# Rewrite of the average-pooling kernel from scheduled tiles to direct instructions, with a runtime loop and hand-placed semaphores

A Trainium2 kernel in Tile, reviewed for correctness before it was run.

## The reference

~~~python
import numpy as np
def setup_inputs():
    return {
        "x": np.random.randn(64, 256, 8192).astype(np.float32),
        "kernel_size": 4,
        "stride": 4,
    }
def reference(x: np.ndarray, kernel_size: int, stride: int) -> np.ndarray:
    batch, channels, length = x.shape
    out_len = (length - kernel_size) // stride + 1
    output = np.zeros((batch, channels, out_len), dtype=np.float32)
    for i in range(out_len):
        start = i * stride
        output[:, :, i] = np.mean(x[:, :, start : start + kernel_size], axis=2)
    return output
import numpy as _np_drawn
_drawn = setup_inputs
def setup_inputs():
    _np_drawn.random.seed(22242034)
    return _drawn()
~~~

## The kernel before

This version passed the check below.

~~~python
from contextlib import ExitStack
import concourse.bass as bass
import concourse.tile as tile
from concourse import mybir
from concourse._compat import with_exitstack
FULL = 16384
PAIR = 2
SINGLE = 8
TAIL = (8192, 4608, 3584)
@with_exitstack
def kernel_body(
    ctx: ExitStack,
    tc: tile.TileContext,
    x: bass.AP,
    kernel_size: bass.AP,
    stride: bass.AP,
    out: bass.AP,
):
    nc = tc.nc
    K, S = int(kernel_size), int(stride)
    assert K == S == 4
    B, C, L = x.shape
    assert L % K == 0
    P = nc.NUM_PARTITIONS
    dt = x.dtype
    add, mult = mybir.AluOpType.add, mybir.AluOpType.mult
    xf = x.rearrange("b c l -> (b c l)")
    of = out.rearrange("b c l -> (b c l)")
    blocks = B * C * L // P // FULL
    assert blocks * P * FULL == B * C * L and sum(TAIL) == FULL and blocks % PAIR == 0
    M = FULL // K
    pin = ctx.enter_context(tc.tile_pool(name="xin", bufs=2))
    pout = ctx.enter_context(tc.tile_pool(name="res", bufs=2))
    def load(xt, a, w):
        src = xf[P * a : P * (a + w)].rearrange("(p m) -> p m", p=P)
        nc.sync.dma_start(out=xt, in_=src)
    def store(engine, o, a, n, m):
        dst = of[P * a : P * (a + n * m)].rearrange("(b p m) -> p b m", b=n, p=P)
        engine.dma_start(out=dst, in_=o.rearrange("p (b m) -> p b m", b=n))
    def sums(xt, o):
        w = xt.shape[1]
        nc.vector.tensor_tensor(out=xt[:, : w // 2], in0=xt[:, ::2], in1=xt[:, 1::2], op=add)
        nc.vector.tensor_tensor(
            out=o, in0=xt[:, : w // 2 : 2], in1=xt[:, 1 : w // 2 : 2], op=add
        )
    xs = {}
    end = blocks - 2
    xe = xf[P * end * FULL :].rearrange("(p m) -> p m", p=P)
    oe = of[P * end * M :].rearrange("(p m) -> p m", p=P)
    edges = [FULL + sum(TAIL[:i]) for i in range(len(TAIL) + 1)]
    pieces = list(zip(edges[:-1], edges[1:]))
    def fetch(i):
        xt = xs[i] = pin.tile([P, FULL], dt, name="xt")
        if i < end:
            load(xt[:, :], i * FULL, FULL)
        elif i == end:
            nc.sync.dma_start(out=xt[:, :], in_=xe[:, :FULL])
        else:
            for a, b in pieces:
                nc.sync.dma_start(out=xt[:, a - FULL : b - FULL], in_=xe[:, a:b])
    fetch(0)
    fetch(1)
    for i in range(blocks - 1):
        k = i % PAIR
        if k == 0:
            ot = pout.tile([P, PAIR * M], dt, name="ot")
        sums(xs.pop(i)[:, :], ot[:, k * M : (k + 1) * M])
        if i + 2 < blocks:
            fetch(i + 2)
        if i == end:
            nc.scalar.mul(ot[:, :M], ot[:, :M], 1.0 / K)
        elif k == PAIR - 1 or i < SINGLE:
            n = 1 if i < SINGLE else PAIR
            o = ot[:, (k + 1 - n) * M : (k + 1) * M]
            nc.scalar.mul(o, o, 1.0 / K)
            store(nc.scalar, o, (i + 1 - n) * M, n, M)
    xt = xs.pop(blocks - 1)
    for a, b in pieces:
        o = ot[:, a // K : b // K]
        sums(xt[:, a - FULL : b - FULL], o)
        if b == 2 * FULL:
            nc.vector.tensor_scalar(out=o, in0=o, scalar1=1.0 / K, scalar2=None, op0=mult)
        else:
            nc.scalar.mul(o, o, 1.0 / K)
        if a == FULL:
            nc.sync.dma_start(out=oe[:, : b // K], in_=ot[:, : b // K])
        else:
            nc.scalar.dma_start(out=oe[:, a // K : b // K], in_=o)
_INS = ['x', 'kernel_size', 'stride']
_OUTS = [((64, 256, 2048), 'float32')]
_NUMBERS = {'kernel_size': 4, 'stride': 4}
def kernel(**inputs):
    import numpy as _np
    import concourse.bacc as _bacc
    import concourse.tile as _tile
    from concourse import mybir as _mybir
    from concourse.bass_utils import run_bass_kernel_spmd as _run
    nc = _bacc.Bacc("TRN2", target_bir_lowering=False, num_devices=1)
    arrays, args = {}, []
    for name in _INS:
        if name in _NUMBERS:
            args.append(_NUMBERS[name])
            continue
        a = _np.ascontiguousarray(inputs[name])
        if a.dtype.kind in "iu":
            a = a.astype(_np.int64)
        arrays[f"in_{name}_dram"] = a
        args.append(nc.dram_tensor(f"in_{name}_dram", a.shape, _mybir.dt.from_np(a.dtype), kind="ExternalInput").ap())
    for i, (shape, dtype) in enumerate(_OUTS):
        dt = _mybir.dt.from_np(_np.dtype(dtype))
        args.append(nc.dram_tensor(f"out_{i}_dram", shape, dt, kind="ExternalOutput").ap())
    with _tile.TileContext(nc) as tc:
        kernel_body(tc, *args)
    r = _run(nc, [arrays], core_ids=[0])
    got = tuple(r.results[0][f"out_{i}_dram"] for i in range(len(_OUTS)))
    return got[0]
~~~

## The change

The kernel averages each group of four neighbouring floats, streaming 64 blocks of [128, 16384] through two input buffers and two paired output buffers. The rewrite ends the tile scheduling early and issues instructions directly, so that 60 blocks run in a compact loop of 15 trips of four blocks on SP, DVE and Activation alone. Every wait subtracts what it waited for, so each semaphore keeps its meaning from trip to trip. One `tensor_reduce` per block replaces the two adds in the steady state, and the last block is loaded and stored in pieces to shorten the tail.

~~~diff
--- before.py
+++ after.py
@@ -4,9 +4,9 @@
 from concourse import mybir
 from concourse._compat import with_exitstack
 FULL = 16384
 PAIR = 2
-SINGLE = 8
+ROUND = 2 * PAIR
 TAIL = (8192, 4608, 3584)
 @with_exitstack
 def kernel_body(
     ctx: ExitStack,
@@ -23,70 +23,92 @@
     assert L % K == 0
     P = nc.NUM_PARTITIONS
     dt = x.dtype
     add, mult = mybir.AluOpType.add, mybir.AluOpType.mult
-    xf = x.rearrange("b c l -> (b c l)")
-    of = out.rearrange("b c l -> (b c l)")
+    tc.close()
+    tc.compile()
+    M = FULL // K
     blocks = B * C * L // P // FULL
-    assert blocks * P * FULL == B * C * L and sum(TAIL) == FULL and blocks % PAIR == 0
-    M = FULL // K
-    pin = ctx.enter_context(tc.tile_pool(name="xin", bufs=2))
-    pout = ctx.enter_context(tc.tile_pool(name="res", bufs=2))
-    def load(xt, a, w):
-        src = xf[P * a : P * (a + w)].rearrange("(p m) -> p m", p=P)
-        nc.sync.dma_start(out=xt, in_=src)
-    def store(engine, o, a, n, m):
-        dst = of[P * a : P * (a + n * m)].rearrange("(b p m) -> p b m", b=n, p=P)
-        engine.dma_start(out=dst, in_=o.rearrange("p (b m) -> p b m", b=n))
-    def sums(xt, o):
-        w = xt.shape[1]
-        nc.vector.tensor_tensor(out=xt[:, : w // 2], in0=xt[:, ::2], in1=xt[:, 1::2], op=add)
+    loop = blocks - ROUND
+    assert blocks * P * FULL == B * C * L and blocks % ROUND == 0 and sum(TAIL) == FULL
+    xb = x.rearrange("b c l -> (b c l)").rearrange("(n p m) -> n p m", p=P, m=FULL)
+    ob = out.rearrange("b c l -> (b c l)").rearrange("(n p m) -> p n m", p=P, m=M)
+    xt0 = ctx.enter_context(nc.sbuf_tensor([P, FULL], dt))
+    xt1 = ctx.enter_context(nc.sbuf_tensor([P, FULL], dt))
+    ot0 = ctx.enter_context(nc.sbuf_tensor([P, PAIR * M], dt))
+    ot1 = ctx.enter_context(nc.sbuf_tensor([P, PAIR * M], dt))
+    xt, ot = [xt0, xt1], [ot0, ot1]
+    full = [nc.alloc_semaphore(f"full{k}") for k in range(2)]
+    piece = [nc.alloc_semaphore(f"piece{k}") for k in range(len(TAIL))]
+    free = nc.alloc_semaphore("free")
+    scaled = nc.alloc_semaphore("scaled")
+    scaled_last = nc.alloc_semaphore("scaled_last")
+    stored = [nc.alloc_semaphore(f"stored{k}") for k in range(2)]
+    def take(engine, sem, n):
+        engine.wait_ge(sem, n).then_inc(sem, -n)
+    def load(i, k):
+        nc.sync.dma_start(out=xt[k][:, :], in_=xb[i]).then_inc(full[k], 16)
+    def scale(o, done):
+        nc.vector.drain()
+        means = nc.vector.tensor_scalar(out=o, in0=o, scalar1=1.0 / K, scalar2=None, op0=mult)
+        means.then_inc(done, 1)
+    def pair(i, q, ahead):
+        for k in range(PAIR):
+            take(nc.vector, full[k], 16)
+            if k == 0:
+                take(nc.vector, stored[q], 16)
+            nc.vector.tensor_reduce(
+                out=ot[q][:, k * M : (k + 1) * M],
+                in_=xt[k][:, :].rearrange("p (m k) -> p m k", k=K),
+                op=add,
+                axis=mybir.AxisListType.X,
+            ).then_inc(free, 1)
+            take(nc.sync, free, 1)
+            ahead(k)
+        scale(ot[q][:, :], scaled)
+        take(nc.scalar, scaled, 1)
+        o = ot[q][:, :].rearrange("p (n m) -> p n m", n=PAIR)
+        nc.scalar.dma_start(out=ob[:, bass.ds(i, PAIR), :], in_=o).then_inc(stored[q], 16)
+    def sums(t, o, loaded):
+        w = t.shape[1]
+        take(nc.vector, loaded, 16)
+        nc.vector.tensor_tensor(out=t[:, : w // 2], in0=t[:, ::2], in1=t[:, 1::2], op=add)
+        nc.vector.drain()
         nc.vector.tensor_tensor(
-            out=o, in0=xt[:, : w // 2 : 2], in1=xt[:, 1 : w // 2 : 2], op=add
+            out=o, in0=t[:, : w // 2 : 2], in1=t[:, 1 : w // 2 : 2], op=add
         )
-    xs = {}
-    end = blocks - 2
-    xe = xf[P * end * FULL :].rearrange("(p m) -> p m", p=P)
-    oe = of[P * end * M :].rearrange("(p m) -> p m", p=P)
-    edges = [FULL + sum(TAIL[:i]) for i in range(len(TAIL) + 1)]
+    for k in range(2):
+        load(k, k)
+        nc.scalar.sem_inc(stored[k], 16)
+    edges = [sum(TAIL[:i]) for i in range(len(TAIL) + 1)]
     pieces = list(zip(edges[:-1], edges[1:]))
-    def fetch(i):
-        xt = xs[i] = pin.tile([P, FULL], dt, name="xt")
-        if i < end:
-            load(xt[:, :], i * FULL, FULL)
-        elif i == end:
-            nc.sync.dma_start(out=xt[:, :], in_=xe[:, :FULL])
+    xe, oe = xb[blocks - 1], ob[:, blocks - 1, :]
+    def ahead_of_last(k):
+        if k == 0:
+            load(blocks - 2, 0)
         else:
-            for a, b in pieces:
-                nc.sync.dma_start(out=xt[:, a - FULL : b - FULL], in_=xe[:, a:b])
-    fetch(0)
-    fetch(1)
-    for i in range(blocks - 1):
-        k = i % PAIR
-        if k == 0:
-            ot = pout.tile([P, PAIR * M], dt, name="ot")
-        sums(xs.pop(i)[:, :], ot[:, k * M : (k + 1) * M])
-        if i + 2 < blocks:
-            fetch(i + 2)
-        if i == end:
-            nc.scalar.mul(ot[:, :M], ot[:, :M], 1.0 / K)
-        elif k == PAIR - 1 or i < SINGLE:
-            n = 1 if i < SINGLE else PAIR
-            o = ot[:, (k + 1 - n) * M : (k + 1) * M]
-            nc.scalar.mul(o, o, 1.0 / K)
-            store(nc.scalar, o, (i + 1 - n) * M, n, M)
-    xt = xs.pop(blocks - 1)
-    for a, b in pieces:
-        o = ot[:, a // K : b // K]
-        sums(xt[:, a - FULL : b - FULL], o)
-        if b == 2 * FULL:
-            nc.vector.tensor_scalar(out=o, in0=o, scalar1=1.0 / K, scalar2=None, op0=mult)
-        else:
-            nc.scalar.mul(o, o, 1.0 / K)
-        if a == FULL:
-            nc.sync.dma_start(out=oe[:, : b // K], in_=ot[:, : b // K])
-        else:
-            nc.scalar.dma_start(out=oe[:, a // K : b // K], in_=o)
+            for sem, (a, b) in zip(piece, pieces):
+                nc.sync.dma_start(out=xt[1][:, a:b], in_=xe[:, a:b]).then_inc(sem, 16)
+    engines = (mybir.EngineType.SP, mybir.EngineType.DVE, mybir.EngineType.Activation)
+    with nc.Fori(0, loop // ROUND, 1, engines=engines) as r:
+        for q in range(2):
+            i = r * ROUND + q * PAIR
+            pair(i, q, lambda k: load(i + (PAIR + k), k))
+    pair(loop, 0, ahead_of_last)
+    take(nc.vector, stored[1], 16)
+    o = ot[1][:, :M]
+    sums(xt[0][:, :], o, full[0])
+    scale(o, scaled_last)
+    take(nc.sync, scaled_last, 1)
+    nc.sync.dma_start(out=ob[:, blocks - 2, :], in_=o).then_inc(stored[1], 16)
+    for sem, (a, b) in zip(piece, pieces):
+        o = ot[1][:, M + a // K : M + b // K]
+        sums(xt[1][:, a:b], o, sem)
+        scale(o, scaled)
+        take(nc.scalar, scaled, 1)
+        nc.scalar.dma_start(out=oe[:, a // K : b // K], in_=o).then_inc(stored[1], 16)
+    take(nc.sync, stored[0], 16)
+    take(nc.sync, stored[1], 16 * (1 + len(TAIL)))
 _INS = ['x', 'kernel_size', 'stride']
 _OUTS = [((64, 256, 2048), 'float32')]
 _NUMBERS = {'kernel_size': 4, 'stride': 4}
 def kernel(**inputs):
~~~

## The check

The check is the build for the chip, then a run in the instruction-level simulator with its race detector on. The run must end, and the outputs must be finite and agree with the reference within bounds. The ways it can end:

A. it passes
B. a data race: two accesses to the same memory (SBUF, PSUM or DRAM) that nothing orders, a PSUM bank conflict among them
C. a semaphore race: a wait that different increments can meet, or an increment or clear that is not ordered with a wait and can change what the wait sees
D. deadlock or hang: instructions wait on each other for ever, whether the build finds the cycle, the simulator stops, or the run times out
E. NaN or inf turns up in an output or on the way
F. wrong values: finite, but they differ from the reference by more than the check allows
G. a read of memory that was never written or still holds another tile's data, or an access out of bounds
H. the build refuses the kernel: no space, an operand or instruction that the hardware rules do not allow, or a check of the builder such as low-precision accumulation
I. the chip stops the program with an error

## The review, before the run

**Input buffers.** SP's load DMA writes `xt[k]` and signals `full[k]`; DVE reads it after `take(nc.vector, full[k], 16)`. The reduce carries `.then_inc(free, 1)`, and SP issues the next load only after `take(nc.sync, free, 1)`. Overwrite after read is therefore ordered. DVE's subtraction of 16 precedes the reduce that permits the next load, so one DMA at a time counts on each `full[k]`.

**Output buffers.** DVE writes `ot[q]` after `take(nc.vector, stored[q], 16)`. Activation stores it after `take(nc.scalar, scaled, 1)`. `nc.scalar.sem_inc(stored[k], 16)` supplies the credit for first use. The reduce-to-scale dependency on DVE is covered by `nc.vector.drain()`. The Trainium skill's VectorE page says program order does not protect a same-engine read after write, so these drains are needed. They stand before every dependent operation, including between the two adds of `sums`.

**Counts.**
- `full[0]`: 1 + 30 + 1 = 32 loads; 30 + 1 + 1 takes.
- `full[1]`: 1 + 30 loads; 30 + 1 takes.
- Each `piece`: one load, one take.
- `free`: 60 + 2 increments; 62 takes.
- `scaled`: 30 + 1 + 3 increments; the same number of takes. `scaled_last`: one each.
- `stored[0]`: 1 + 15 + 1 credits of 16; 15 + 1 + 1 takes.
- `stored[1]`: 1 + 15 credits, drained by 15 loop takes and the take before the tail. Then four stores, and one final wait for `16 * (1 + len(TAIL))` = 64. No intermediate wait can be met by a mixture of those four DMAs.

**Deadlock.** SP primes two loads and Activation primes two store credits, so DVE can start. In the tail SP waits on `scaled_last` only after issuing block 62 and all three pieces of block 63. Activation's four post-loop takes follow DVE's order: one pair, then three pieces. No cycle is found.

**Shared counters, the least trusted semaphores.** The second `free` increment of a pair is not ordered after SP's subtraction for the first, so the value can reach 2. `scaled` can also run ahead, and further in the tail. Each has one producer in FIFO order and one consumer, so the n-th take still needs the n-th increment. A detector that treats a subtraction like a clear might object, but the counting is sound.

**Indices.** The highest loop load is block 56 + 2 + 3 = 61 and the highest loop store covers 58 and 59. `pair(loop, 0, ...)` handles 60 and 61 while loading 62 and 63. The lambda uses `i` within its own trip. Input and output both divide as (n p m) with m in ratio 4, so the mapping agrees.

**Space and layout.** 2 × 64 KiB + 2 × 32 KiB = 192 KiB per partition, the same as before; the skill's SBUF page gives about 208 KiB usable. Load and paired-store shapes match those of the old version.

**Overlap inside `sums`.** The in-place add writes j after reading 2j and 2j+1. The earlier passing version used the same access patterns. In-place scaling uses identical input and output.

**Uninitialised reads and numerics.** Every read has a completed producer. The reduction adds four fp32 values along the innermost axis, and multiplication by 0.25 is exact up to underflow.

**Builder.** The calls `tc.close()` and `tc.compile()` before the enclosing context exits, a negative `then_inc` on a wait, and `xb[i]` with a runtime index all depend on the builder accepting them. Nothing shown contradicts them, but nothing proves them either. The place that deserves the least trust is this hand-over together with the subtracting `take`.

Chances: A 64%, B 5%, C 12%, D 4%, E 1%, F 2%, G 2%, H 9%, I 1%.

Forecast: A.

## The result

The version passed the check. It also gave the right result on a Trainium2 chip.

## An earlier try

An earlier version of this change failed with a semaphore race:

~~~text
SemaphoreRace: DVE (I-225) increments semaphore 107:scaled from 0 to 1 and is not ordered after Activation (I-194)'s wait for it >= 1, which can be met by Activation (I-193) (incremented it to 1) and also by this update: on hardware the wait may pass after either.
~~~

From that version to this one:

~~~diff
--- before.py
+++ after.py
@@ -40,7 +40,6 @@
     full = [nc.alloc_semaphore(f"full{k}") for k in range(2)]
     piece = [nc.alloc_semaphore(f"piece{k}") for k in range(len(TAIL))]
     free = nc.alloc_semaphore("free")
-    sums_done = nc.alloc_semaphore("sums_done")
     scaled = nc.alloc_semaphore("scaled")
     scaled_last = nc.alloc_semaphore("scaled_last")
     stored = [nc.alloc_semaphore(f"stored{k}") for k in range(2)]
@@ -48,30 +47,35 @@
         engine.wait_ge(sem, n).then_inc(sem, -n)
     def load(i, k):
         nc.sync.dma_start(out=xt[k][:, :], in_=xb[i]).then_inc(full[k], 16)
-    def sums(t, o, loaded, result_free=None):
-        w = t.shape[1]
-        pairs = nc.vector.tensor_tensor(out=t[:, : w // 2], in0=t[:, ::2], in1=t[:, 1::2], op=add)
-        pairs.wait_op(loaded, 16, "sem-ge").then_inc(loaded, -16)
+    def scale(o, done):
         nc.vector.drain()
-        if result_free is not None:
-            take(nc.vector, result_free, 16)
-        return nc.vector.tensor_tensor(
-            out=o, in0=t[:, : w // 2 : 2], in1=t[:, 1 : w // 2 : 2], op=add
-        )
-    def scale(o, done):
-        take(nc.scalar, sums_done, 1)
-        nc.scalar.mul(o, o, 1.0 / K).then_inc(done, 1)
+        means = nc.vector.tensor_scalar(out=o, in0=o, scalar1=1.0 / K, scalar2=None, op0=mult)
+        means.then_inc(done, 1)
     def pair(i, q, ahead):
         for k in range(PAIR):
-            o = ot[q][:, k * M : (k + 1) * M]
-            sums(xt[k][:, :], o, full[k], stored[q] if k == 0 else None).then_inc(free, 1)
+            take(nc.vector, full[k], 16)
+            if k == 0:
+                take(nc.vector, stored[q], 16)
+            nc.vector.tensor_reduce(
+                out=ot[q][:, k * M : (k + 1) * M],
+                in_=xt[k][:, :].rearrange("p (m k) -> p m k", k=K),
+                op=add,
+                axis=mybir.AxisListType.X,
+            ).then_inc(free, 1)
             take(nc.sync, free, 1)
             ahead(k)
-        nc.vector.drain().then_inc(sums_done, 1)
         scale(ot[q][:, :], scaled)
         take(nc.scalar, scaled, 1)
         o = ot[q][:, :].rearrange("p (n m) -> p n m", n=PAIR)
         nc.scalar.dma_start(out=ob[:, bass.ds(i, PAIR), :], in_=o).then_inc(stored[q], 16)
+    def sums(t, o, loaded):
+        w = t.shape[1]
+        take(nc.vector, loaded, 16)
+        nc.vector.tensor_tensor(out=t[:, : w // 2], in0=t[:, ::2], in1=t[:, 1::2], op=add)
+        nc.vector.drain()
+        nc.vector.tensor_tensor(
+            out=o, in0=t[:, : w // 2 : 2], in1=t[:, 1 : w // 2 : 2], op=add
+        )
     for k in range(2):
         load(k, k)
         nc.scalar.sem_inc(stored[k], 16)
@@ -90,24 +94,16 @@
             i = r * ROUND + q * PAIR
             pair(i, q, lambda k: load(i + (PAIR + k), k))
     pair(loop, 0, ahead_of_last)
+    take(nc.vector, stored[1], 16)
     o = ot[1][:, :M]
-    sums(xt[0][:, :], o, full[0], stored[1])
-    nc.vector.drain().then_inc(sums_done, 1)
+    sums(xt[0][:, :], o, full[0])
     scale(o, scaled_last)
     take(nc.sync, scaled_last, 1)
     nc.sync.dma_start(out=ob[:, blocks - 2, :], in_=o).then_inc(stored[1], 16)
     for sem, (a, b) in zip(piece, pieces):
         o = ot[1][:, M + a // K : M + b // K]
         sums(xt[1][:, a:b], o, sem)
-        if b == FULL:
-            nc.vector.drain()
-            means = nc.vector.tensor_scalar(
-                out=o, in0=o, scalar1=1.0 / K, scalar2=None, op0=mult
-            )
-            means.then_inc(scaled, 1)
-        else:
-            nc.vector.drain().then_inc(sums_done, 1)
-            scale(o, scaled)
+        scale(o, scaled)
         take(nc.scalar, scaled, 1)
         nc.scalar.dma_start(out=oe[:, a // K : b // K], in_=o).then_inc(stored[1], 16)
     take(nc.sync, stored[0], 16)
~~~

## Why

**`scaled`, decided by the earlier try.** In the earlier version two engines raised this semaphore. `scale` held `nc.scalar.mul(o, o, 1.0 / K).then_inc(done, 1)`, and the branch `if b == FULL` held `means.then_inc(scaled, 1)` on DVE. `TAIL` sums to 16384, so that branch was the last piece only.

DVE worked on that piece without waiting for Activation to finish the piece before it. Its increment could therefore meet an earlier Activation wait. The report says this: the wait "can be met by Activation (I-193) (incremented it to 1) and also by this update". A wait passed that way would let the store read an output that had not been scaled.

In the passing version every increment of `scaled` comes from `means = nc.vector.tensor_scalar(...)` followed by `means.then_inc(done, 1)`. Every take of it is `take(nc.scalar, scaled, 1)`. After the loop DVE may still run up to four increments ahead (one pair, three pieces). The n-th take still cannot pass before the n-th increment, because DVE makes them in order. The check accepts this run-ahead.

**`free`.** DVE alone increments it and SP alone takes it. It can reach 2 within a pair. The next reduce on `xt[0]` needs a load that SP issues only after its first take, so the count stays bounded and each load follows its own reduce.

**`scaled_last`.** Block 62 is stored by SP, so its signal has its own semaphore. With `scaled` shared instead, SP and Activation could each take the other's increment (not run).

**`stored`, which has takers on two engines.** DVE takes it in the loop and once more after it for each buffer, and SP takes it at the end. SP's final take of `stored[0]` cannot steal a loop store's credit. DVE's last take of `stored[0]` precedes a reduce in `pair(loop, 0, ahead_of_last)`, and SP has already waited for that reduce through `free`.

For `stored[1]`, DVE's `take(nc.vector, stored[1], 16)` precedes the increment of `scaled_last`, which SP takes first. The four tail stores then meet one wait for 64. A wait for 16 could have been met by any of them (not run).

**`full[k]`.** DVE subtracts 16 before the reduce that releases the buffer, so only one load at a time counts on each `full[k]`. Each tail piece has a semaphore of its own. This matters because three loads into `xt[1]` can be in flight together.

**Same-engine dependencies on DVE.** `nc.vector.drain()` stands before the scaling in `scale` and between the two adds in `sums`. The Trainium skill's VectorE page, "VectorE: DVE Perf Modes", says that program order does not make such a read safe. Leaving one out would expose the scaling, or the second add, to stale values (not run).

**Indices.** The last trip has r = 14, so its loads end at 14·4 + 2 + 3 = 61 and its stores at 59. Blocks 60 to 63 follow in the unrolled tail.

**Not settled.** Between the two versions the loop's two adds also became one `tensor_reduce`, all scaling moved to DVE, and `sums_done` disappeared. No run isolates one of these. The report shows only one fault, so it does not tell whether the earlier version had others.

## On a chip

A pass in the simulator is not a proof for the chip, where the skill's VectorE page reports stale same-engine reads without a semaphore or an intervening operation. Here the version also gave the right result on a Trainium2 chip, which supports the ordering but is not a proof for every timing.

## The review in hindsight

The forecast of A was right. The deciding step was on the shared counters: "Each has one producer in FIFO order and one consumer, so the n-th take still needs the n-th increment." The earlier try shows this is the property that matters, since it failed on the same semaphore when Activation and DVE both raised it.

There is one real gap. For `stored[0]` and `stored[1]` the review lists counts of credits and takes, and for `stored[1]` it also states the order without the link that enforces it; these semaphores are taken by DVE and also by SP. Equal totals do not show that SP's final take comes after DVE's last one. The missing link is `take(nc.sync, free, 1)` in the last pair for `stored[0]`, and `take(nc.sync, scaled_last, 1)` for `stored[1]`. The conclusion stands, but the argument was not written.

## What to carry to other kernels

When semaphores are placed by hand and waits subtract, list for each semaphore every engine that raises it and every engine that takes it. Where one compute engine raises it on completion, in order, and one engine takes it, the n-th take needs the n-th increment; still check that running ahead cannot reuse a buffer too early. Several DMAs in flight on one semaphore are not such a producer, since they need not complete in issue order. If a second engine also raises it, check that no wait can be met by its increment in place of the one meant: for example, order its increment after the earlier waits, take all the increments with one wait for their total, or give it a semaphore of its own. Look hardest at special cases in a tail, where one piece is handled by a different engine from the rest; equal totals do not reveal the mix.
